# Two-layer trunk of feed-forward, convolution-attention mixer and layer-norm blocks

A Trainium2 kernel in Tile, and a series of changes to it. Each change is traced through the code, then its result is given.

The kernel runs two layers, each made of `ffn`, `mixer` and a second `ffn`, with the activations kept transposed in SBUF as the pair `xh`/`xl` and the residual in `r`. The fp32 projections are formed by `mm3` from three FP32R matmuls on high and low parts, most of them produced by `split` on the scalar and vector engines. In `ffn`, `up_seven` computes two gate and two up tiles over both token halves with seven block products, while `steps` adds the previous chunk's down projection into `r`. All layer norms but the last run as generators (`Norm.run`) that the following code advances, so their work interleaves with the next matmuls. Tile orders all engines through the accesses to each tile, and each tag's `bufs` limits how many of its tiles are live.

## The inputs

The reference program's inputs, by name, type and shape:

~~~text
x: float32 [1, 512, 1024]
meta_tokens: float32 [16, 1024]
ffn1_w_up: float32 [2, 1024, 5632]
ffn1_w_down: float32 [2, 2816, 1024]
mix_w_in: float32 [2, 1024, 4000]
mix_b_gate: float32 [2, 2, 1024]
conv_w: float32 [2, 3, 512]
q_norm_g: float32 [2, 256]
w_uq: float32 [2, 256, 768]
kv_norm_g: float32 [2, 128]
w_ukv: float32 [2, 128, 1024]
w_br_conv: float32 [2, 512, 1024]
w_br_mla: float32 [2, 512, 1024]
w_o: float32 [2, 1024, 1024]
ffn2_w_up: float32 [2, 1024, 5632]
ffn2_w_down: float32 [2, 2816, 1024]
ln_g: float32 [2, 3, 1024]
ln_b: float32 [2, 3, 1024]
~~~

## The kernel

This version passes the check below.

~~~python
from contextlib import ExitStack, contextmanager
import numpy as np
import concourse.bass as bass
import concourse.tile as tile
from concourse import mybir
from concourse.masks import make_identity
from concourse._compat import with_exitstack
F32 = mybir.dt.float32
F32R = mybir.dt.float32r
BF16 = mybir.dt.bfloat16
I32 = mybir.dt.int32
AF = mybir.ActivationFunctionType
ALU = mybir.AluOpType
AX = mybir.AxisListType
P = 128
D = 1024
KD = D // P
KH = KD // 2
SEQ = 512
META = 16
T = SEQ + META
DEPTH = 2
D_FF = 2816
HEADS = 8
NOPE = 64
ROPE = 32
QKD = NOPE + ROPE
ALPHA2 = 2.0 * (2 * DEPTH) ** 0.25
LN_EPS4 = 4.0 * 1e-5
RMS_EPS = 1e-6
NEG = -1e30
SCALE = QKD ** -0.5
FULL = ((0, 256), (256, 272))
TRIM = ((16, 256), (272, 256))
EVEN = {FULL: ((0, 264), (264, 264)), TRIM: TRIM}
CHUNKS = ((0, 2), (2, 4), (4, 6), (6, 7), (7, 9), (9, 11))
FFN_PS, MIX_PS = 4, 6
KTILES = (0, 128, 256, 384, 400)
C_B, C_C, C_H, C_CQ, C_KV, C_KR, C_GA, C_GB = 0, 512, 1024, 1536, 1792, 1920, 1952, 2976
@with_exitstack
def trunk(ctx: ExitStack, tc: tile.TileContext, x, meta, f1_up, f1_dn, w_in, b_gate, conv_w, qn_g, w_uq,
          kvn_g, w_ukv, w_bc, w_bm, w_o, f2_up, f2_dn, ln_g, ln_b, rope, out):
    nc = tc.nc
    V, S, G, PE = nc.vector, nc.scalar, nc.gpsimd, nc.tensor
    const = ctx.enter_context(tc.tile_pool(name="const", bufs=1))
    tp = ctx.enter_context(tc.tile_pool(name="tmp", bufs=9))
    rawp = ctx.enter_context(tc.tile_pool(name="raw", bufs=4))
    wp = ctx.enter_context(tc.tile_pool(name="wp", bufs=4))
    banks = []
    @contextmanager
    def psum_split(n):
        with tc.tile_pool(name="psp", bufs=1, space=bass.MemoryType.PSUM, reuse_waits="tile") as pool:
            banks.append((pool, n))
            yield
            banks.pop()
    def psum():
        pool, n = banks[-1]
        return pool.tile([P, 512], F32, name="ps", bufs=n)
    def psum2():
        pool, n = banks[-1]
        return pool.tile([P, 512], F32, name="pf", bufs=8 - n)
    def tmp(w=272):
        return tp.tile([P, 272], F32, name="t")[:, :w]
    def split(hi, lo, src):
        S.copy(hi, src)
        V.tensor_tensor(lo, src, hi.bitcast(F32), op=ALU.subtract)
    def mm3(ps, lhs, rhs, first, last, more=False):
        PE.matmul(ps, lhsT=lhs[0], rhs=rhs[0], start=first, stop=False, skip_group_check=more)
        PE.matmul(ps, lhsT=lhs[0], rhs=rhs[1], start=False, stop=False, skip_group_check=more)
        PE.matmul(ps, lhsT=lhs[1], rhs=rhs[0], start=False, stop=last, skip_group_check=more)
    def raw_tile(pool=rawp):
        return pool.tile([P, 1024], F32, name="raw")
    def unit(pool=wp, k=8, c=P):
        return [pool.tile([P, 1024], F32R, name=n)[:, :k * c].rearrange("p (k c) -> p k c", c=c)
                for n in ("wh", "wl")]
    def load(src, kc, cols, pool=rawp):
        raw = raw_tile(pool)[:, :kc * cols].rearrange("p (k c) -> p k c", c=cols)
        nc.sync.dma_start(raw, src.rearrange("(k p) c -> p k c", p=P))
        return raw
    def operand(raw, pool=wp):
        u = unit(pool, raw.shape[1], raw.shape[2])
        split(*u, raw)
        return u
    def columns(src, c, pool=wp):
        return operand(load(src[:, c:c + P], KD, P), pool)
    idf = const.tile([P, P], F32, name="idf")
    make_identity(nc, idf)
    idb = const.tile([P, P], BF16, name="idb")
    make_identity(nc, idb)
    ones = const.tile([P, P], F32, name="ones")
    G.memset(ones, 1.0 / D)
    strip = const.tile([P, 256], BF16, name="strip")
    G.memset(strip, 0.0)
    G.affine_select(out=strip, in_=strip, pattern=[[1, 256]], compare_op=ALU.is_ge, fill=NEG, base=-P,
                    channel_multiplier=-1)
    strip2 = const.tile([P, 256], BF16, name="strip2")
    G.memset(strip2, 0.0)
    G.affine_select(out=strip2, in_=strip2, pattern=[[-1, 256]], compare_op=ALU.is_ge, fill=NEG, base=0,
                    channel_multiplier=1)
    lastm = const.tile([P, 16], BF16, name="lastm")
    G.memset(lastm, 0.0)
    G.affine_select(out=lastm, in_=lastm, pattern=[[1, 16]], compare_op=ALU.is_ge, fill=NEG, base=112,
                    channel_multiplier=-1)
    G.affine_select(out=lastm, in_=lastm, pattern=[[0, 16]], compare_op=ALU.is_ge, fill=NEG, base=-112,
                    channel_multiplier=1)
    cosT = const.tile([P, T], F32, name="cosT")
    sinT = const.tile([P, T], F32, name="sinT")
    prm = const.tile([P, 160], F32, name="prm")
    LG, LB, BG, QG, KG, CW = 0, 48, 96, 128, 132, 134
    def col(i):
        return prm[:, i:i + 1]
    xh = const.tile([P, KD, T], F32R, name="xh")
    xl = const.tile([P, KD, T], F32R, name="xl")
    r = const.tile([P, KD, T], F32, name="r")
    def tokens_in(xt, c0):
        for k in range(KD):
            ps = psum()[:, :256]
            for i in range(2):
                PE.transpose(ps[:, i * P:(i + 1) * P], xt[i][:, k * P:(k + 1) * P], idf)
            split(xh[:, k, c0:c0 + 256], xl[:, k, c0:c0 + 256], ps)
            yield
    def load_tokens(pool, i0):
        xt = [raw_tile(pool) for _ in range(2)]
        for i in range(2):
            nc.sync.dma_start(xt[i], x[0, (i0 + i) * P:(i0 + i + 1) * P, :])
        return xt
    with tc.tile_pool(name="xload", bufs=1, reuse_waits="tile") as xp, psum_split(4):
        mt = xp.tile([META, D], F32, name="mt")
        xt = load_tokens(rawp, 0)
        nc.sync.dma_start(mt, meta)
        for _ in tokens_in(xt, META):
            pass
        pm = psum()
        for k in range(KD):
            PE.transpose(pm[:, k * META:(k + 1) * META], mt[:, k * P:(k + 1) * P], idf[0:META, 0:META])
        split(xh[:, :, 0:META], xl[:, :, 0:META], pm[:, 0:KD * META].rearrange("p (k c) -> p k c", c=META))
    def rest_in(pool):
        xt = load_tokens(pool, 2)
        pa, pb = tmp(P), tmp(P)[0:32]
        G.memset(pb, 0.0)
        for dst, src in ((pa[0:48], ln_g.rearrange("l s (m p) -> (l s m) p", p=P)),
                         (pa[48:96], ln_b.rearrange("l s (m p) -> (l s m) p", p=P)),
                         (pa[96:128], b_gate.rearrange("l s (m p) -> (l s m) p", p=P)),
                         (pb[0:4], qn_g.rearrange("l (m p) -> (l m) p", p=P)), (pb[4:6], kvn_g),
                         (pb[6:30], conv_w.rearrange("l s (m p) -> (l s m) p", p=P)),
                         (cosT, rope[0]), (sinT, rope[1])):
            nc.gpsimd.dma_start(dst, src)
        yield
        yield from tokens_in(xt, META + 256)
        ps = psum()
        PE.transpose(ps[:, 0:P], pa, idf)
        PE.transpose(ps[:, P:P + 32], pb, idf[0:32, 0:32])
        V.tensor_copy(prm[:, 0:160], ps[:, 0:160])
        V.tensor_scalar(prm[:, BG:BG + 32], prm[:, BG:BG + 32], 0.5, None, op0=ALU.mult)
        for m in range(KD):
            V.tensor_tensor(r[:, m, :], xh[:, m, :].bitcast(F32), xl[:, m, :].bitcast(F32), op=ALU.add)
            if m % 4 == 3:
                yield
    TOKENS = {256: (128, 2), 272: (68, 4)}
    def small(n, nt):
        return tp.tile([P, 8], F32, name="sm", bufs=8)[0:n, 0:nt]
    def token_sums(ps, at, parts, n, nt):
        for i in range(nt):
            for j, a in enumerate(parts):
                PE.matmul(ps[0:n, at + 2 * i:at + 2 * i + 2], lhsT=a[:, i * n:(i + 1) * n], rhs=ones[:, 0:2],
                          start=j == 0, stop=j == len(parts) - 1)
        return ps[0:n, at:at + 2 * nt].rearrange("p (i c) -> p i c", c=2)[:, :, 0]
    def spread(c, n, nt, act, ps):
        ps = ps[:, :n * nt]
        for i in range(nt):
            dg = tmp(n)[0:n]
            if act:
                S.activation(dg, idf[0:n, 0:n], AF.Copy, scale=c[:, i:i + 1])
            else:
                V.tensor_scalar(dg, idf[0:n, 0:n], c[:, i:i + 1], None, op0=ALU.mult)
            PE.matmul(ps[:, i * n:(i + 1) * n], lhsT=ones[0:n, :], rhs=dg, start=True, stop=True)
        return ps
    def rsqrt(v, n, nt, by=float(D)):
        y, t, u = small(n, nt), small(n, nt), small(n, nt)
        V.tensor_scalar(y.bitcast(I32), v.bitcast(I32), 1, None, op0=ALU.logical_shift_right)
        V.tensor_scalar(y.bitcast(I32), y.bitcast(I32), -1.0, float(0x5f3759df), op0=ALU.mult, op1=ALU.add)
        V.tensor_tensor(t, y, y, op=ALU.mult)
        V.scalar_tensor_tensor(t, t, -0.5, v, op0=ALU.mult, op1=ALU.mult)
        V.scalar_tensor_tensor(y, t, 1.5, y, op0=ALU.add, op1=ALU.mult)
        V.tensor_tensor(t, y, y, op=ALU.mult)
        V.scalar_tensor_tensor(t, t, 0.375, v, op0=ALU.mult, op1=ALU.mult)
        V.scalar_tensor_tensor(u, t, -1.25, t, op0=ALU.add, op1=ALU.mult)
        V.tensor_scalar(u, u, by / 0.375, 1.875 * by, op0=ALU.mult, op1=ALU.add)
        V.tensor_tensor(y, u, y, op=ALU.mult)
        return y
    class Norm:
        def __init__(self, idx, pool):
            self.idx, self.pool, self.sums, self.y = idx, pool, {}, {}
        def sums_tile(self, i, w):
            return self.pool.tile([P, 272], F32, name=("rs", "rq")[i], bufs=1)[:, :w]
        def shift_by(self, q0, w, i):
            ps = psum()[:, :w]
            PE.matmul(ps, lhsT=ones, rhs=r[:, 0, q0:q0 + w], start=True, stop=True)
            s = self.sums_tile(i, w)
            V.tensor_scalar(s, ps, float(KD), None, op0=ALU.mult)
            return s
        def add(self, m, q0, w):
            rm = r[:, m, q0:q0 + w]
            sq = tmp(w)
            S.activation(sq, rm, AF.Square)
            if m == 0:
                self.sums[q0] = (rm, sq)
            else:
                s, q = self.sums[q0]
                if m == 1:
                    self.sums[q0] = [self.sums_tile(i, w) for i in range(2)]
                s2, q2 = self.sums[q0]
                V.tensor_tensor(s2, s, rm, op=ALU.add)
                G.tensor_tensor(q2, q, sq, op=ALU.add)
        def run(self, q0, w):
            idx = self.idx
            n, nt = TOKENS[w]
            s, q = self.sums[q0]
            ps = psum2()
            mean = token_sums(ps, 0, (s,), n, nt)
            ex2 = token_sums(ps, 2 * nt, (q,), n, nt)
            mu, mud, v = small(n, nt), small(n, nt), small(n, nt)
            V.tensor_copy(mu, mean)
            V.tensor_scalar(mud, mean, float(D), None, op0=ALU.mult)
            V.tensor_tensor(v, mu, mu, op=ALU.mult)
            V.scalar_tensor_tensor(v, ex2, LN_EPS4, v, op0=ALU.add, op1=ALU.subtract)
            y = rsqrt(v, n, nt)
            yield
            mean = tmp(w)
            S.copy(mean, spread(mud, n, nt, True, psum2()))
            for m in range(KD):
                rm = r[:, m, q0:q0 + w]
                G.tensor_tensor(rm, rm, mean, op=ALU.subtract)
            yield
            y = spread(y, n, nt, False, psum2())
            yield
            for m in range(KD):
                rm = r[:, m, q0:q0 + w]
                hi, lo = [t[:, m, q0:q0 + w] for t in (xh, xl)]
                g, b = [col(i + idx * KD + m) for i in (LG, LB)]
                V.scalar_tensor_tensor(rm, rm, g, y, op0=ALU.mult, op1=ALU.mult)
                if idx % 3:
                    S.activation(rm, rm, AF.Identity, bias=b)
                    split(hi, lo, rm)
                else:
                    S.activation(hi, rm, AF.Identity, bias=b)
                    V.scalar_tensor_tensor(lo, rm, b, hi.bitcast(F32), op0=ALU.add, op1=ALU.subtract)
                yield
    def add_x(m, q0, w, eng):
        rm = r[:, m, q0:q0 + w]
        eng.tensor_tensor(rm, xh[:, m, q0:q0 + w].bitcast(F32), xl[:, m, q0:q0 + w].bitcast(F32), op=ALU.add)
        return rm
    def project(ps, u, nk, rhs, q0, w):
        for k in range(nk):
            mm3(ps, (u[0][:, k, :], u[1][:, k, :]), (rhs[0][:, k, q0:q0 + w], rhs[1][:, k, q0:q0 + w]),
                k == 0, k == nk - 1)
    def combos(hv, th, tl):
        (qa, w), (qb, _) = hv
        for k in range(KH):
            a1, b1, a2, b2 = [r[:, m, q:q + w] for m in (k, KH + k) for q in (qa, qb)]
            t1, t2, t3, nt4 = [tmp(w) for _ in range(4)]
            for i, (t, x1, x2) in enumerate(((t1, b1, a1), (t2, b2, t1), (t3, b2, b1), (nt4, a2, t2))):
                G.tensor_tensor(t, x1, x2, op=ALU.subtract)
                split(th[:, i, k, :w], tl[:, i, k, :w], t)
    def up_start(hp, dp, w_up, hv, pending, th, tl):
        def half(i, p, pool):
            c = i * D_FF + 2 * p * P
            return [operand(load(w_up[k * 512:(k + 1) * 512, c:c + 256], KH, 256), pool) for k in range(2)]
        def product(o, j, q0, w):
            ps = psum()[:, :w]
            for k in range(KD):
                mm3(ps, [t[:, k % KH, j * P:(j + 1) * P] for t in o[k // KH]], [t[:, k, q0:q0 + w] for t in (xh, xl)],
                    k == 0, k == KD - 1)
            return ps
        hs = [[hp.tile([P, T], F32R, name=n) for n in ("hh", "hl")] for _ in range(4)]
        def silu(o, j, m, q0, w):
            ps = product(o, j, q0, w)
            sg[m, q0] = tmp(w)
            S.activation(sg[m, q0], ps, AF.Silu)
        def times(o, j, m, q0, w):
            ps = product(o, j, q0, w)
            hh, hl = [t[:, q0:q0 + w] for t in hs[m]]
            t = sg.pop((m, q0))
            V.tensor_tensor(t, t, ps, op=ALU.mult)
            split(hh, hl, t)
        sg = {}
        def step(part):
            if part == 0:
                next(pending, None)
        g0, u0, g1 = half(0, 0, wp), half(1, 0, wp), half(0, 1, dp)
        for part, (q0, w) in enumerate(hv):
            for j in range(2):
                silu(g0, j, j, q0, w)
                step(part)
                times(u0, j, j, q0, w)
                step(part)
            if part == 0:
                for _ in pending:
                    pass
            for j in range(2):
                silu(g1, j, 2 + j, q0, w)
        combos(EVEN[hv], th, tl)
        u1 = half(1, 1, wp)
        for q0, w in hv:
            for j in range(2):
                times(u1, j, 2 + j, q0, w)
        return hs
    def up_seven(hp, fp, w_up, f, hv, mid, th, tl):
        (qa, w), (qb, _) = hv
        g1, u2, u1, g2 = [load(w_up[k * 512:(k + 1) * 512, c:c + 256], KH, 256, pool)
                          for k, c, pool in ((0, f * P, rawp), (1, D_FF + f * P, fp), (0, D_FF + f * P, rawp),
                                             (1, f * P, rawp))]
        x1a, x2a, x2b = [[t[:, k0:k0 + KH, q:q + w] for t in (xh, xl)] for k0, q in ((0, qa), (KH, qa), (KH, qb))]
        t1, t2, t3, nt4 = [[t[:, i, :, :w] for t in (th, tl)] for i in range(4)]
        def product(ps, u, xs, first):
            for j in range(2):
                for k in range(KH):
                    mm3(ps[j], [t[:, k, j * P:(j + 1) * P] for t in u], [t[:, k, :] for t in xs],
                        first and k == 0, k == KH - 1, not first)
        def pair():
            return [psum()[:, :w] for _ in range(2)]
        hs = [[hp.tile([P, T], F32R, name=n) for n in ("hh", "hl")] for _ in range(2)]
        m1, u2s, u3s, sg = [[tmp(w) for _ in range(2)] for _ in range(4)]
        pa, pb = pair(), pair()
        product(pa, operand(g1), x1a, True)
        for j in range(2):
            S.copy(m1[j], pa[j])
        s1 = raw_tile(fp).rearrange("p (k c) -> p k c", c=256)
        V.tensor_tensor(s1, u1, u2, op=ALU.add)
        V.tensor_tensor(u1, g1, u1, op=ALU.subtract)
        V.tensor_tensor(g1, s1, g1, op=ALU.subtract)
        product(pb, operand(g1), t2, True)
        for j in range(2):
            V.tensor_tensor(u2s[j], pb[j], m1[j], op=ALU.add)
        mid[0]()
        if mid[2]:
            mid[1]()
        product(pa, operand(g2), x2a, False)
        V.tensor_tensor(g2, g2, g1, op=ALU.subtract)
        for j in range(2):
            S.activation(sg[j], pa[j], AF.Silu)
        product(pb, operand(u1), t3, False)
        for j in range(2):
            V.tensor_tensor(u3s[j], pb[j], m1[j], op=ALU.add)
        product(pb, operand(u2), nt4, False)
        for j in range(2):
            hh, hl = hs[j]
            V.tensor_tensor(m1[j], pb[j], m1[j], op=ALU.add)
            V.tensor_tensor(sg[j], sg[j], m1[j], op=ALU.mult)
            split(hh[:, qa:qa + w], hl[:, qa:qa + w], sg[j])
        if mid[2]:
            mid[2](hs)
        pc = pair()
        product(pc, operand(s1), t1, True)
        if mid[2]:
            mid[3]()
        for j in range(2):
            V.tensor_tensor(u3s[j], pc[j], u3s[j], op=ALU.add)
        if not mid[2]:
            mid[1]()
        product(pc, operand(g2), x2b, False)
        if mid[2]:
            mid[3]()
        for j in range(2):
            hh, hl = hs[j]
            V.tensor_tensor(u2s[j], pc[j], u2s[j], op=ALU.add)
            S.activation(u2s[j], u2s[j], AF.Silu)
            V.tensor_tensor(u2s[j], u2s[j], u3s[j], op=ALU.mult)
            split(hh[:, qb:qb + w], hl[:, qb:qb + w], u2s[j])
        return hs
    def ffn(l, w_up, w_dn, idx, hv, pending, tail=None):
        with tc.tile_pool(name="ffn_t", bufs=1, reuse_waits="tile") as ttp, \
                tc.tile_pool(name="ffn_h", bufs=8, reuse_waits="tile") as hp, \
                tc.tile_pool(name="ffn_w", bufs=2, reuse_waits="tile") as dp, psum_split(FFN_PS):
            th, tl = [ttp.tile([P, 4, KH, 264], F32R, name=n) for n in ("th", "tl")]
            norm = Norm(idx, dp)
            down = tail(dp) if tail else down_features(hv, norm)
            def weights(ci, mp, pool):
                f0, f1 = [2 * c for c in CHUNKS[ci]]
                return load(w_dn[f0 * P:f1 * P, mp * 256:(mp + 1) * 256], f1 - f0, 256, pool)
            def by_tile(u, n):
                return [[t[:, k, :] for t in u] for k in range(n)]
            def steps(ci, hs, mps):
                def step(_=None):
                    for mp in mps:
                        u = by_tile(operand(weights(ci, mp, rawp), dp), len(hs))
                        for part in range(2):
                            down(ci, hs, mp, u, part)
                return step
            def last_units():
                for mp in range(4):
                    raw = weights(last, mp, dp)
                    if mp < 2:
                        ds.append(by_tile(operand(raw, dp), 4))
                    else:
                        ds.append([])
                        for k in range(0, 4, 2):
                            u = [hp.tile([P, T], F32R, name=n)[:, :512].rearrange("p (k c) -> p k c", c=256)
                                 for n in ("hh", "hl")]
                            split(*u, raw[:, k:k + 2, :])
                            ds[mp] += by_tile(u, 2)
            def down_last(hs, part):
                for mp in range(4):
                    down(last, hs, mp, ds[mp], part)
            def early(now):
                last_units()
                down_last(ready + now, 0)
            ds, last = [], len(CHUNKS) - 1
            hs = up_start(hp, dp, w_up, hv, pending if l or idx else pending(dp), th, tl)
            prev = hs
            for ci, (p0, p1) in enumerate(CHUNKS[1:], 1):
                ready = []
                for p in range(p0, p1):
                    mps = ((0, 1), (2, 3)) if p1 - p0 == 1 else ((0,), (1,)) if p == p0 else ((2,), (3,))
                    mid = [steps(ci - 1, prev, mp) for mp in mps] + ([early, down.step] if p == 10 else [None])
                    ready += up_seven(hp, dp, w_up, 2 * p, EVEN[hv], mid, th, tl)
                prev = ready
            if tail:
                down.close()
            down_last(prev, 1)
            return down.end()
    def down_features(hv, norm):
        def down(ci, hs, mp, u, part):
            q0, w = hv[part]
            n = len(hs)
            for j in range(2):
                m = 2 * mp + j
                final = ci == len(CHUNKS) - 1
                ps = psum()[:, :w] if final else psum2()[:, :w]
                for k in range(n):
                    mm3(ps, [t[:, j * P:(j + 1) * P] for t in u[k]], [t[:, q0:q0 + w] for t in hs[k]],
                        k == 0, k == n - 1)
                if ci == 0:
                    rm = r[:, m, q0:q0 + w]
                    V.scalar_tensor_tensor(rm, rm, ALPHA2, ps, op0=ALU.mult, op1=ALU.add)
                    if m == 0:
                        shifts[part] = norm.shift_by(q0, w, part)
                    G.tensor_tensor(rm, rm, shifts[part], op=ALU.subtract)
                else:
                    rm = r[:, m, q0:q0 + w]
                    V.tensor_tensor(rm, rm, ps, op=ALU.add)
                if final:
                    norm.add(m, q0, w)
                    if part:
                        if m:
                            step()
                        if m > 5:
                            step()
        def step():
            if "run" not in state:
                state["run"] = norm.run(*hv[0])
            next(state["run"], None)
        def end():
            return norm.run(*hv[1])
        state = {}
        shifts = {}
        down.step, down.end = step, end
        return down
    def down_tokens(l):
        rt = r.rearrange("p k t -> p (k t)")[:, 0:4 * D].rearrange("p (i d) -> p i d", d=D)
        def make(dp):
            state = {}
            def down(ci, hs, mp, u, part):
                last = ci == len(CHUNKS) - 1
                if ci == 0 and mp == 0 and part == 0:
                    for i in range(4):
                        t0 = META + i * P
                        for half in range(2):
                            ps = psum2()
                            for kk in range(4):
                                k = half * 4 + kk
                                xf = tmp(P)
                                V.tensor_tensor(xf, xh[:, k, t0:t0 + P].bitcast(F32),
                                                xl[:, k, t0:t0 + P].bitcast(F32), op=ALU.add)
                                PE.transpose(ps[:, kk * P:(kk + 1) * P], xf, idf)
                            S.activation(rt[:, i, half * 512:(half + 1) * 512], ps, AF.Copy, scale=ALPHA2)
                for i in (2 * part, 2 * part + 1):
                    ps = psum()[:, :256] if last else psum2()[:, :256]
                    t0 = META + i * P
                    n = len(hs)
                    for k in range(n):
                        mm3(ps, [t[:, t0:t0 + P] for t in hs[k]], u[k], k == 0, k == n - 1)
                    rm = rt[:, i, mp * 256:(mp + 1) * 256]
                    V.tensor_tensor(rm, rm, ps, op=ALU.add)
                    if last and mp % 2:
                        c = mp // 2
                        if c == 0:
                            state[i] = dp.tile([P, 2, 6], F32, name="st", bufs=4)
                        V.bn_stats(state[i][:, c, :], rt[:, i, c * 512:(c + 1) * 512])
                        if c == 1 and part:
                            end(i)
            def close():
                gb = state["gb"] = [wp.tile([P, D], F32R, name=n).bitcast(F32) for n in ("wh", "wl")]
                for t, p in zip(gb, (ln_g, ln_b)):
                    nc.gpsimd.dma_start(t, p[l, 2:3, :].partition_broadcast(P))
                for i in range(2):
                    end(i)
            def end(i):
                gb = state["gb"]
                mv = dp.tile([P, 2], F32, name="mv", bufs=2)
                V.bn_aggr(mv, state[i])
                v, nb = small(P, 1), small(P, 1)
                V.tensor_scalar(v, mv[:, 1:2], LN_EPS4, None, op0=ALU.add)
                y = rsqrt(v, P, 1, 1.0)
                V.tensor_scalar(nb, mv[:, 0:1], y, -1.0, op0=ALU.mult, op1=ALU.mult)
                for c in range(2):
                    cs = slice(c * 512, (c + 1) * 512)
                    rc = rt[:, i, cs]
                    S.activation(rc, rc, AF.Identity, scale=y, bias=nb)
                    V.tensor_tensor(rc, rc, gb[0][:, cs], op=ALU.mult)
                    V.tensor_tensor(rc, rc, gb[1][:, cs], op=ALU.add)
                    nc.sync.dma_start(out[0, i * P:(i + 1) * P, cs], rc)
            down.close, down.step, down.end = close, lambda: None, lambda: None
            return down
        return make
    def mixer(l, hv, pending):
        wi = w_in[l]
        with tc.tile_pool(name="mix_y", bufs=1, reuse_waits="tile") as yp, psum_split(MIX_PS):
            yc = [yp.tile([P, 4, T], F32R, name=f"yc{i}") for i in range(2)]
            ym = [yp.tile([P, 4, T], F32R, name=f"ym{i}") for i in range(2)]
            with tc.tile_pool(name="att", bufs=1, reuse_waits="tile") as ap:
                attention(l, hv, wi, ap, yc, ym, pending)
            with tc.tile_pool(name="mrg", bufs=1, reuse_waits="tile") as mp_:
                return merge(l, hv, wi, yp, mp_, yc, ym)
    def gate(l, hv, wi, i, m2, dst, ps_of):
        for j in range(2):
            u = columns(wi, (C_GA, C_GB)[i] + (m2 + j) * P)
            for q0, w in hv:
                ps = ps_of()[:, :w]
                project(ps, u, KD, (xh, xl), q0, w)
                S.activation(dst(m2 + j, q0, w), ps, AF.Tanh, bias=col(BG + (l * 2 + i) * KD + m2 + j), scale=0.5)
    def attention(l, hv, wi, ap, yc, ym, pending):
        ukv = columns(wi, C_KV)
        raw = load(wi[:, C_KR - 96:C_KR + 32], KD, P)
        ukr = unit()
        for d0, d1, s0 in ((0, 64, 0), (64, 80, 112), (80, 96, 96), (96, 128, 96)):
            split(ukr[0][:, :, d0:d1], ukr[1][:, :, d0:d1], raw[:, :, s0:s0 + d1 - d0])
        ckn = [ap.tile([P, T], F32R, name=f"ckn{i}") for i in range(2)]
        cqn = [ap.tile([P, 2, T], F32R, name=f"cqn{i}") for i in range(2)]
        cs_of = {}
        def conv_c(j, uc, part):
            if part == 0:
                cs_of[j] = [ap.tile([P, T + 2], F32, name=n, bufs=1) for n in ("cs", "u")]
            q0, w = FULL[part]
            ps = psum2()[:, :w]
            project(ps, uc, KD, (xh, xl), q0, w)
            S.copy(cs_of[j][0][:, q0:q0 + w], ps)
        def conv_h(j, uh, part):
            cs, u = cs_of[j]
            q0, w = FULL[part]
            if part == 0:
                G.memset(u[:, 0:2], 0.0)
            ps = psum2()[:, :w]
            project(ps, uh, KD, (xh, xl), q0, w)
            V.tensor_tensor(u[:, 2 + q0:2 + q0 + w], cs[:, q0:q0 + w], ps, op=ALU.mult)
        def conv(j):
            if j:
                for step, c in ((conv_c, C_C), (conv_h, C_H)):
                    uu = columns(wi, c + j * P)
                    for part in range(2):
                        step(j, uu, part)
            cs, u = cs_of[j]
            s0 = hv[0][0]
            cw = [col(CW + (l * 3 + i) * 4 + j) for i in range(3)]
            S.activation(cs[:, s0:T], u[:, s0:T], AF.Copy, scale=cw[0])
            for i in (1, 2):
                V.scalar_tensor_tensor(cs[:, s0:T], u[:, s0 + i:T + i], cw[i], cs[:, s0:T], op0=ALU.mult,
                                       op1=ALU.add)
            ub = columns(wi, C_B + j * P)
            for q0, w in hv:
                ps = psum2()[:, :w]
                project(ps, ub, KD, (xh, xl), q0, w)
                V.tensor_tensor(cs[:, q0:q0 + w], cs[:, q0:q0 + w], ps, op=ALU.mult)
                split(yc[0][:, j, q0:q0 + w], yc[1][:, j, q0:q0 + w], cs[:, q0:q0 + w])
        kt = [[ap.tile([P, T], F32R, name=f"kt{i}{j}") for j in range(2)] for i in range(2)]
        zt = [ap.tile([P, 5, P], BF16, name="zt0")] * 2
        for i in range(2):
            G.memset(zt[i], 0.0)
            G.memset(kt[i][0][96:97, :].bitcast(F32), -1.0)
            G.memset(kt[i][1][96:97, :].bitcast(F32), 0.0)
        with tc.tile_pool(name="low", bufs=1, reuse_waits="tile") as lp, \
                tc.tile_pool(name="low_w", bufs=2, reuse_waits="tile") as lwp:
            ckv, krot = [lp.tile([P, T], F32, name=n) for n in ("ckv", "krot")]
            cq = [lp.tile([P, T], F32, name=f"cq{i}") for i in range(2)]
            ucq = [columns(wi, C_CQ + j * P) for j in range(2)]
            def first(part):
                q0, w = FULL[part]
                n, nt = TOKENS[w]
                ps = psum()[:, :w]
                project(ps, ukv, KD, (xh, xl), q0, w)
                S.copy(ckv[:, q0:q0 + w], ps)
                sk = tmp(w)
                S.activation(sk, ps, AF.Square)
                step(part)
                ps = psum()[:, :w]
                project(ps, ukr, KD, (xh, xl), q0, w)
                step(part)
                a, b = tmp(w), tmp(w)
                V.tensor_tensor(a[64:96], ps[96:128], cosT[96:128, q0:q0 + w], op=ALU.mult)
                V.tensor_tensor(b[64:96], ps[64:96], sinT[64:96, q0:q0 + w], op=ALU.mult)
                V.tensor_tensor(krot[64:96, q0:q0 + w], a[64:96], b[64:96], op=ALU.add)
                sq = []
                for j in range(2):
                    ps = psum()[:, :w]
                    project(ps, ucq[j], KD, (xh, xl), q0, w)
                    S.copy(cq[j][:, q0:q0 + w], ps)
                    t = tmp(w)
                    S.activation(t, ps, AF.Square)
                    sq.append(t)
                for _ in range(KD + 1):
                    step(part)
                return sk, sq
            def step(part):
                if part == 0:
                    next(pending, None)
            def second(part, sk, sq):
                n, nt = TOKENS[FULL[part][1]]
                v = small(n, 2 * nt)
                for i, (parts, mul) in enumerate((((sk,), 8.0), (sq, 4.0))):
                    V.tensor_scalar(v[:, i * nt:(i + 1) * nt], token_sums(psum(), 0, parts, n, nt), mul, RMS_EPS,
                                    op0=ALU.mult, op1=ALU.add)
                return rsqrt(v, n, 2 * nt)
            def third(part, res):
                q0, w = FULL[part]
                n, nt = TOKENS[w]
                for i, of in enumerate((((ckv, KG + l, ckn[0], ckn[1]),),
                                        [(cq[j], QG + 2 * l + j, cqn[0][:, j], cqn[1][:, j]) for j in range(2)])):
                    y = spread(res[:, i * nt:(i + 1) * nt], n, nt, False, psum())
                    for c, gi, hi, lo in of:
                        c = c[:, q0:q0 + w]
                        V.scalar_tensor_tensor(c, c, col(gi), y, op0=ALU.mult, op1=ALU.mult)
                        split(hi[:, q0:q0 + w], lo[:, q0:q0 + w], c)
            sums = first(0)
            uc, uh = [columns(wi, c, lwp) for c in (C_C, C_H)]
            conv_c(0, uc, 0)
            conv_h(0, uh, 0)
            res = second(0, *sums)
            sums = first(1)
            third(0, res)
            res = second(1, *sums)
            conv_c(0, uc, 1)
            conv_h(0, uh, 1)
            third(1, res)
            for i in range(2):
                split(kt[i][0][64:96, :], kt[i][1][64:96, :], krot[64:96, :])
        heads(l, hv, wi, ckn, cqn, kt, zt, ym, conv)
    def heads(l, hv, wi, *args):
        with tc.tile_pool(name="hds", bufs=1, reuse_waits="tile") as ap:
            heads_in(l, hv, wi, ap, *args)
    def heads_in(l, hv, wi, ap, ckn, cqn, kt, zt, ym, conv):
        qt = [[ap.tile([P, T], F32R, name=f"qt{i}{j}") for j in range(2)] for i in range(2)]
        for i in range(2):
            G.memset(qt[i][1][96:97, :].bitcast(F32), 0.0)
        def group_weights(g):
            r1 = raw_tile()[:, 0:512]
            r2 = raw_tile()[:, 0:768].rearrange("p (k c) -> p k c", c=384)
            nc.sync.dma_start(r1, w_ukv[l][:, g * 512:(g + 1) * 512])
            nc.sync.dma_start(r2, w_uq[l][:, g * 384:(g + 1) * 384].rearrange("(k p) c -> p k c", p=P))
            ua, ub = unit(), unit()
            kv = r1.rearrange("p (h t c) -> p t h c", t=2, c=64)
            split(*[t[:, 0:4, :].rearrange("p a b -> p (a b)").rearrange("p (t h c) -> p t h c", t=2, c=64)
                    for t in ua], kv)
            for k in range(2):
                q4 = r2[:, k].rearrange("p (h c) -> p h c", c=96)
                split(*[t[:, 4 + 2 * k:6 + 2 * k, :].rearrange("p a b -> p (a b)").rearrange("p (h c) -> p h c", c=64)
                        for t in ua], q4[:, :, 0:64])
                for d, d0, d1, s0 in ((0, 0, 32, 64), (1, 0, 16, 80), (1, 16, 32, 64)):
                    split(*[t[:, 2 * k + d, :].rearrange("p (h c) -> p h c", c=32)[:, :, d0:d1] for t in ub],
                          q4[:, :, s0:s0 + d1 - d0])
            return ua, ub
        def values(ua):
            hi, lo = [ap.tile([P, 5, 2, 192], F32R, name=n) for n in ("vh", "vl")]
            G.memset(hi[:, :, :, 64:128].bitcast(F32), 1.0)
            G.memset(lo[:, :, :, 64:128].bitcast(F32), 0.0)
            rhs = [t[:, 2:4, :].rearrange("p a b -> p (a b)") for t in ua]
            for i, k0 in enumerate(KTILES):
                ps = psum()[:, :256]
                mm3(ps, (ckn[0][:, k0:k0 + P], ckn[1][:, k0:k0 + P]), rhs, True, True)
                p4 = ps.rearrange("p (a b c) -> p a b c", a=2, b=2)
                for b in range(2):
                    split(hi[:, i, :, b * P:b * P + 64], lo[:, i, :, b * P:b * P + 64], p4[:, :, b, :])
            return hi, lo
        def rotary(ub):
            qr = [ap.tile([P, T], F32R, name=n) for n in ("qrh", "qrl")]
            for q0, w in hv:
                p = [psum()[:, :w] for _ in range(2)]
                for d in range(2):
                    for k in range(2):
                        mm3(p[d], [t[:, 2 * k + d, :] for t in ub], [t[:, k, q0:q0 + w] for t in cqn], k == 0, k == 1)
                a, b = tmp(w), tmp(w)
                V.tensor_tensor(a, p[0], cosT[:, q0:q0 + w], op=ALU.mult)
                V.tensor_tensor(b, p[1], sinT[:, q0:q0 + w], op=ALU.mult)
                V.tensor_tensor(a, a, b, op=ALU.add)
                split(qr[0][:, q0:q0 + w], qr[1][:, q0:q0 + w], a)
            return qr
        def pair_prep(ua, qr, pr):
            b0 = pr % 2
            for q0, w in FULL:
                ps = psum()[:, :w]
                mm3(ps, [t[:, b0, :] for t in ua], [t[:, q0:q0 + w] for t in ckn], True, True)
                for b in range(2):
                    split(kt[b][0][0:64, q0:q0 + w], kt[b][1][0:64, q0:q0 + w], ps[b * 64:b * 64 + 64])
            for q0, w in hv:
                ps = psum()[:, :w]
                for k in range(2):
                    mm3(ps, [t[:, 4 + 2 * k + b0, :] for t in ua], [t[:, k, q0:q0 + w] for t in cqn], k == 0, k == 1)
                for b in range(2):
                    split(qt[b][0][0:64, q0:q0 + w], qt[b][1][0:64, q0:q0 + w], ps[b * 64:b * 64 + 64])
            s0 = hv[0][0]
            for b in range(2):
                row = 32 * (2 * b0 + b)
                for i in range(2):
                    nc.gpsimd.dma_start(qt[b][i][64:96, s0:T], qr[i][row:row + 32, s0:T])
        starts = (16, 144, 272, 400) if hv is TRIM else (0, 128, 256, 384, 400)
        def maxima(b):
            q, k, z = qt[b], kt[b], zt[b]
            for i, s in enumerate(starts):
                lhs = q[0][0:96, s:s + P]
                n = s + P
                parts = [(0, max(n, 256))] if n <= 512 else [(0, 256), (256, 272)]
                mx = ap.tile([P, 2], F32, name="mx", bufs=6)
                for pi, (k0, w) in enumerate(parts):
                    ps = psum()[:, :w]
                    m0 = max(s, k0) - k0
                    masked = k0 + w > s
                    PE.matmul(ps, lhsT=lhs, rhs=k[0][0:96, k0:k0 + w], start=True, stop=not masked)
                    if masked:
                        PE.matmul(ps[:, m0:w], lhsT=idb, rhs=strip2[:, 0:w - m0], start=False, stop=True)
                    V.reduce_max(z[:, i, 96:97] if len(parts) == 1 else mx[:, pi:pi + 1], ps, axis=AX.X)
                if len(parts) == 2:
                    V.tensor_tensor(z[:, i, 96:97], mx[:, 0:1], mx[:, 1:2], op=ALU.max)
            for q0, w in hv:
                ps = psum()[:, :w]
                a = q0
                for i, s in enumerate(starts):
                    e = min(q0 + w, s + P)
                    if a < e and a >= s:
                        PE.matmul(ps[:, a - q0:e - q0], lhsT=z[:, i, :], rhs=idb[:, a - s:e - s], start=True, stop=True)
                        a = e
                S.copy(q[0][96:97, q0:q0 + w], ps[96:97])
        def scores(b, vals, pr):
            q, k = qt[b], kt[b]
            vh, vl = vals
            res = {}
            for q0, w in hv:
                py = psum()[:, :w]
                todo = []
                for i, k0 in enumerate(KTILES):
                    first = 512 if i == 4 else k0
                    if first < q0 + w:
                        c0 = max(0, first - q0)
                        todo.append((i, k0, c0 if w - c0 <= 64 else 0))
                for n, (i, k0, c0) in enumerate(todo):
                    ww, qs = w - c0, q0 + c0
                    ps = psum()[:, :ww]
                    nm = 16 if i == 4 else min(ww, P - (qs - k0))
                    ksl, qsl = slice(k0, k0 + P), slice(qs, qs + ww)
                    PE.matmul(ps, lhsT=k[0][0:97, ksl], rhs=q[1][0:97, qsl], start=True, stop=False)
                    PE.matmul(ps, lhsT=k[1][0:97, ksl], rhs=q[0][0:97, qsl], start=False, stop=False)
                    PE.matmul(ps, lhsT=k[0][0:97, ksl], rhs=q[0][0:97, qsl], start=False, stop=nm <= 0)
                    if nm > 0:
                        m = lastm if i == 4 else strip[:, P + qs - k0:P + qs - k0 + nm]
                        PE.matmul(ps[:, 0:nm], lhsT=idb, rhs=m, start=False, stop=True)
                    pf = tmp(ww)
                    S.activation(pf, ps, AF.Exp, scale=SCALE)
                    p = [ap.tile([P, 272], F32R, name=nm_, bufs=3)[:, :ww] for nm_ in ("ph", "pl")]
                    split(*p, pf)
                    v0 = b * 64
                    mm3(py[:, c0:w], (vh[:, i, pr % 2, v0:v0 + P], vl[:, i, pr % 2, v0:v0 + P]), p, n == 0,
                        n == len(todo) - 1)
                res[q0] = py
            return res
        def normal(pr, pys):
            for q0, w in hv:
                a, b = pys[0][q0], pys[1][q0]
                d = tmp(w)
                S.copy(d[0:64], a[64:128])
                S.copy(d[64:128], b[0:64])
                V.reciprocal(d, d)
                V.tensor_tensor(d[0:64], a[0:64], d[0:64], op=ALU.mult)
                V.tensor_tensor(d[64:128], b[64:128], d[64:128], op=ALU.mult)
                split(ym[0][:, pr, q0:q0 + w], ym[1][:, pr, q0:q0 + w], d)
        def gate_a(m2):
            gate(l, hv, wi, 0, m2, lambda m, q0, w: r[:, m, q0:q0 + w], psum2)
        conv(0)
        for pr in range(4):
            if pr % 2 == 0:
                ua, ub = group_weights(pr // 2)
                vals = values(ua)
                qr = rotary(ub)
            pair_prep(ua, qr, pr)
            for b in range(2):
                maxima(b)
            pys = [scores(b, vals, pr) for b in range(2)]
            normal(pr, pys)
            gate_a(2 * pr)
            if pr < 3:
                conv(pr + 1)
    def merge(l, hv, wi, yp, mp_, yc, ym):
        mg = [mp_.tile([P, KD, T], F32R, name=f"mg{i}") for i in range(2)]
        norm = Norm(l * 3 + 1, mp_)
        for m2 in range(0, KD, 2):
            tb = {}
            def hold(m, q0, w):
                tb[m, q0] = tmp(w)
                return tb[m, q0]
            gate(l, hv, wi, 1, m2, hold, psum)
            for i, (wbr, y) in enumerate(((w_bc, yc), (w_bm, ym))):
                ub = operand(load(wbr[l][:, m2 * P:(m2 + 2) * P], 4, 256))
                for j in range(2):
                    m = m2 + j
                    for q0, w in hv:
                        ps = psum()[:, :w]
                        project(ps, [t[:, :, j * P:(j + 1) * P] for t in ub], 4, y, q0, w)
                        th = r[:, m, q0:q0 + w] if i == 0 else tb[m, q0]
                        V.scalar_tensor_tensor(th, th, 1.0, ps, op0=ALU.add, op1=ALU.mult)
                        if i == 1:
                            V.tensor_tensor(th, th, r[:, m, q0:q0 + w], op=ALU.add)
                            split(mg[0][:, m, q0:q0 + w], mg[1][:, m, q0:q0 + w], th)
        for i, (q0, w) in enumerate(hv):
            rm = add_x(0, q0, w, G)
            s = norm.shift_by(q0, w, i)
            V.tensor_scalar(s, s, ALPHA2, None, op0=ALU.mult)
            for m in range(KD):
                if m:
                    rm = add_x(m, q0, w, G)
                V.scalar_tensor_tensor(rm, rm, ALPHA2, s, op0=ALU.mult, op1=ALU.subtract)
        def proj_o(m, u, q0, w):
            ps = psum()[:, :w]
            project(ps, u, KD, mg, q0, w)
            rm = r[:, m, q0:q0 + w]
            V.tensor_tensor(rm, rm, ps, op=ALU.add)
            norm.add(m, q0, w)
        units = []
        for m in range(KD):
            raw = load(w_o[l][:, m * P:(m + 1) * P], KD, P)
            if m < 4:
                u = operand(raw)
            else:
                t = yp.tile([P, 4, T], F32R, name=("yc0", "yc1", "ym0", "ym1")[m - 4]).rearrange("p a b -> p (a b)")
                u = [t[:, i * D:(i + 1) * D].rearrange("p (k c) -> p k c", c=P) for i in range(2)]
                split(*u, raw)
            units.append(u)
            proj_o(m, u, *hv[0])
        run = None
        for m in range(KD):
            proj_o(m, units[m], *hv[1])
            run = run or norm.run(*hv[0])
            for _ in range((1, 1, 0, 2, 2, 2, 2, 1)[m]):
                next(run, None)
        return norm.run(*hv[1])
    pending = rest_in
    for l in range(DEPTH):
        last = l == DEPTH - 1
        hv = TRIM if last else FULL
        pending = ffn(l, f1_up[l], f1_dn[l], l * 3, FULL, pending)
        pending = mixer(l, hv, pending)
        pending = ffn(l, f2_up[l], f2_dn[l], l * 3 + 2, hv, pending, down_tokens(l) if last else None)
_INS = ['x', 'meta_tokens', 'ffn1_w_up', 'ffn1_w_down', 'mix_w_in', 'mix_b_gate', 'conv_w', 'q_norm_g', 'w_uq',
        'kv_norm_g', 'w_ukv', 'w_br_conv', 'w_br_mla', 'w_o', 'ffn2_w_up', 'ffn2_w_down', 'ln_g', 'ln_b']
def _rope_rows():
    f = np.float32
    inv = (f(1.0) / (f(10000.0) ** (np.arange(0, ROPE, 2, dtype=f) / f(ROPE)))).astype(f)
    ang = (np.arange(T, dtype=f)[:, None] * inv[None, :]).astype(f)
    c, s = np.cos(ang).astype(f).T, np.sin(ang).astype(f).T
    return np.ascontiguousarray(np.stack([np.tile(np.concatenate([c, c]), (4, 1)),
                                          np.tile(np.concatenate([-s, s]), (4, 1))]))
def kernel(**inputs):
    import concourse.bacc as _bacc
    from concourse.bass_utils import run_bass_kernel_spmd as _run
    nc = _bacc.Bacc("TRN2", target_bir_lowering=False, num_devices=1)
    arrays, args = {}, []
    named = [(n, np.ascontiguousarray(inputs[n])) for n in _INS] + [("rope", _rope_rows())]
    for name, a in named:
        arrays[f"in_{name}_dram"] = a
        args.append(nc.dram_tensor(f"in_{name}_dram", a.shape, mybir.dt.from_np(a.dtype), kind="ExternalInput").ap())
    args.append(nc.dram_tensor("out_0_dram", (1, SEQ, D), F32, kind="ExternalOutput").ap())
    with tile.TileContext(nc) as tc:
        trunk(tc, *args)
    r = _run(nc, [arrays], core_ids=[0])
    return r.results[0]["out_0_dram"]
~~~

## The check

Each version is built for the chip and then run in the instruction-level simulator with its race detector on. The run must end, and the outputs must be finite and agree with the reference within bounds. A version can fail by a data race (a PSUM bank conflict among them), a semaphore race, a deadlock, NaN or inf, wrong values, a read of memory that it has not written, or a refusal by the build. The simulator fills memory that was never written with NaN and refuses most reads of bytes that still belong to an earlier tile. Tile gives a tile its slot at its first write; tiles of one tag take their slots in the order in which the code first writes them, while other ready work may be reordered; a deadlock over slots is found when the kernel is built.

## Change 1, to the kernel above

~~~diff
--- before.py
+++ after.py
@@ -34,7 +34,7 @@
 TRIM = ((16, 256), (272, 256))
 EVEN = {FULL: ((0, 264), (264, 264)), TRIM: TRIM}
 CHUNKS = ((0, 2), (2, 4), (4, 6), (6, 7), (7, 9), (9, 11))
-FFN_PS, MIX_PS = 4, 6
+FFN_SCR, MIX_SCR = (4, 14), (6, 9)
 KTILES = (0, 128, 256, 384, 400)
 C_B, C_C, C_H, C_CQ, C_KV, C_KR, C_GA, C_GB = 0, 512, 1024, 1536, 1792, 1920, 1952, 2976
 @with_exitstack
@@ -43,16 +43,18 @@
     nc = tc.nc
     V, S, G, PE = nc.vector, nc.scalar, nc.gpsimd, nc.tensor
     const = ctx.enter_context(tc.tile_pool(name="const", bufs=1))
-    tp = ctx.enter_context(tc.tile_pool(name="tmp", bufs=9))
     rawp = ctx.enter_context(tc.tile_pool(name="raw", bufs=4))
     wp = ctx.enter_context(tc.tile_pool(name="wp", bufs=4))
-    banks = []
+    banks, tps = [], []
     @contextmanager
-    def psum_split(n):
-        with tc.tile_pool(name="psp", bufs=1, space=bass.MemoryType.PSUM, reuse_waits="tile") as pool:
+    def scratch(n, t):
+        with tc.tile_pool(name="psp", bufs=1, space=bass.MemoryType.PSUM, reuse_waits="tile") as pool, \
+                tc.tile_pool(name="tmp", bufs=t, reuse_waits="tile") as tp:
             banks.append((pool, n))
+            tps.append(tp)
             yield
             banks.pop()
+            tps.pop()
     def psum():
         pool, n = banks[-1]
         return pool.tile([P, 512], F32, name="ps", bufs=n)
@@ -60,7 +62,7 @@
         pool, n = banks[-1]
         return pool.tile([P, 512], F32, name="pf", bufs=8 - n)
     def tmp(w=272):
-        return tp.tile([P, 272], F32, name="t")[:, :w]
+        return tps[-1].tile([P, 272], F32, name="t")[:, :w]
     def split(hi, lo, src):
         S.copy(hi, src)
         V.tensor_tensor(lo, src, hi.bitcast(F32), op=ALU.subtract)
@@ -103,8 +105,6 @@
                     channel_multiplier=-1)
     G.affine_select(out=lastm, in_=lastm, pattern=[[0, 16]], compare_op=ALU.is_ge, fill=NEG, base=-112,
                     channel_multiplier=1)
-    cosT = const.tile([P, T], F32, name="cosT")
-    sinT = const.tile([P, T], F32, name="sinT")
     prm = const.tile([P, 160], F32, name="prm")
     LG, LB, BG, QG, KG, CW = 0, 48, 96, 128, 132, 134
     def col(i):
@@ -124,7 +124,7 @@
         for i in range(2):
             nc.sync.dma_start(xt[i], x[0, (i0 + i) * P:(i0 + i + 1) * P, :])
         return xt
-    with tc.tile_pool(name="xload", bufs=1, reuse_waits="tile") as xp, psum_split(4):
+    with tc.tile_pool(name="xload", bufs=1, reuse_waits="tile") as xp, scratch(4, 1):
         mt = xp.tile([META, D], F32, name="mt")
         xt = load_tokens(rawp, 0)
         nc.sync.dma_start(mt, meta)
@@ -142,8 +142,7 @@
                          (pa[48:96], ln_b.rearrange("l s (m p) -> (l s m) p", p=P)),
                          (pa[96:128], b_gate.rearrange("l s (m p) -> (l s m) p", p=P)),
                          (pb[0:4], qn_g.rearrange("l (m p) -> (l m) p", p=P)), (pb[4:6], kvn_g),
-                         (pb[6:30], conv_w.rearrange("l s (m p) -> (l s m) p", p=P)),
-                         (cosT, rope[0]), (sinT, rope[1])):
+                         (pb[6:30], conv_w.rearrange("l s (m p) -> (l s m) p", p=P))):
             nc.gpsimd.dma_start(dst, src)
         yield
         yield from tokens_in(xt, META + 256)
@@ -158,7 +157,7 @@
                 yield
     TOKENS = {256: (128, 2), 272: (68, 4)}
     def small(n, nt):
-        return tp.tile([P, 8], F32, name="sm", bufs=8)[0:n, 0:nt]
+        return tps[-1].tile([P, 8], F32, name="sm", bufs=8)[0:n, 0:nt]
     def token_sums(ps, at, parts, n, nt):
         for i in range(nt):
             for j, a in enumerate(parts):
@@ -371,7 +370,8 @@
     def ffn(l, w_up, w_dn, idx, hv, pending, tail=None):
         with tc.tile_pool(name="ffn_t", bufs=1, reuse_waits="tile") as ttp, \
                 tc.tile_pool(name="ffn_h", bufs=8, reuse_waits="tile") as hp, \
-                tc.tile_pool(name="ffn_w", bufs=2, reuse_waits="tile") as dp, psum_split(FFN_PS):
+                tc.tile_pool(name="ffn_w", bufs=2, reuse_waits="tile") as dp, \
+                scratch(*FFN_SCR):
             th, tl = [ttp.tile([P, 4, KH, 264], F32R, name=n) for n in ("th", "tl")]
             norm = Norm(idx, dp)
             down = tail(dp) if tail else down_features(hv, norm)
@@ -515,7 +515,7 @@
         return make
     def mixer(l, hv, pending):
         wi = w_in[l]
-        with tc.tile_pool(name="mix_y", bufs=1, reuse_waits="tile") as yp, psum_split(MIX_PS):
+        with tc.tile_pool(name="mix_y", bufs=1, reuse_waits="tile") as yp, scratch(*MIX_SCR):
             yc = [yp.tile([P, 4, T], F32R, name=f"yc{i}") for i in range(2)]
             ym = [yp.tile([P, 4, T], F32R, name=f"ym{i}") for i in range(2)]
             with tc.tile_pool(name="att", bufs=1, reuse_waits="tile") as ap:
@@ -535,6 +535,9 @@
         ukr = unit()
         for d0, d1, s0 in ((0, 64, 0), (64, 80, 112), (80, 96, 96), (96, 128, 96)):
             split(ukr[0][:, :, d0:d1], ukr[1][:, :, d0:d1], raw[:, :, s0:s0 + d1 - d0])
+        cosT, sinT = [ap.tile([P, T], F32, name=n) for n in ("cosT", "sinT")]
+        nc.gpsimd.dma_start(cosT, rope[0])
+        nc.gpsimd.dma_start(sinT, rope[1])
         ckn = [ap.tile([P, T], F32R, name=f"ckn{i}") for i in range(2)]
         cqn = [ap.tile([P, 2, T], F32R, name=f"cqn{i}") for i in range(2)]
         cs_of = {}
@@ -643,11 +646,11 @@
             third(1, res)
             for i in range(2):
                 split(kt[i][0][64:96, :], kt[i][1][64:96, :], krot[64:96, :])
-        heads(l, hv, wi, ckn, cqn, kt, zt, ym, conv)
+        heads(l, hv, wi, ckn, cqn, kt, zt, ym, conv, cosT, sinT)
     def heads(l, hv, wi, *args):
         with tc.tile_pool(name="hds", bufs=1, reuse_waits="tile") as ap:
             heads_in(l, hv, wi, ap, *args)
-    def heads_in(l, hv, wi, ap, ckn, cqn, kt, zt, ym, conv):
+    def heads_in(l, hv, wi, ap, ckn, cqn, kt, zt, ym, conv, cosT, sinT):
         qt = [[ap.tile([P, T], F32R, name=f"qt{i}{j}") for j in range(2)] for i in range(2)]
         for i in range(2):
             G.memset(qt[i][1][96:97, :].bitcast(F32), 0.0)
~~~

The change gives each phase its own `tmp` pool through `scratch`, with 14 slots in `ffn` and 9 in `mixer`, and loads `cosT` and `sinT` inside `attention`. Two things are to be checked: whether every `tmp` and `small` tile, those of the `pending` generators included, has its last use inside the scope that made it, and whether each phase's pools together fit in SBUF.

`tmp` and `small` take `tps[-1]` when they are called. `return down.end()` and `return norm.run(*hv[1])` hand out generators whose bodies have not begun, so their `small`, `dg` and `mean` tiles are made in the next phase. `Norm.run` yields 3 + 8 = 11 times. `first(0)` advances it 2 + 9 = 11 times, past the last feature tile; `up_start` drains it, and `rest_in` too, with `for _ in pending:`. The part-0 runs get 11 steps in `ffn` and in `merge`. The sums they read lie in `dp` or `mp_`. Every scratch tile therefore ends in its own scope.

Per partition, `const` now takes 53,664 bytes, `raw` 16,384 and `wp` 32,768: 102,816 together. `ffn` adds 33,792 + 33,792 + 26,752 and 14 × 1,088 + 256, giving 212,640. `mixer` peaks in `heads` with 33,792 + 10,048 + 30,912 + 34,752 on top, 212,320. The Trainium skill's SBUF page leaves about 208 KiB, 212,992 bytes, so both fit. `ap` stays open across `heads`, so `rotary` reads live tables.

Verdict: it passes the check.

Result: the version passed the check.

## Change 2, to the kernel above

~~~diff
--- before.py
+++ after.py
@@ -348,8 +348,7 @@
             V.tensor_tensor(m1[j], pb[j], m1[j], op=ALU.add)
             V.tensor_tensor(sg[j], sg[j], m1[j], op=ALU.mult)
             split(hh[:, qa:qa + w], hl[:, qa:qa + w], sg[j])
-        if mid[2]:
-            mid[2](hs)
+        (mid[2] or mid[1])(hs)
         pc = pair()
         product(pc, operand(s1), t1, True)
         if mid[2]:
~~~

The change replaces the guarded `mid[2](hs)` in `up_seven` with `(mid[2] or mid[1])(hs)` and leaves the rest of the function as it was. Two things are to be checked: whether `step` accepts the `hs` argument and still multiplies the `prev` tiles it was built with, and whether `down` adds each product of a chunk to its accumulator exactly once.

The inner function is declared `def step(_=None)`, so a call with `hs` is legal. The argument is dropped: `down(ci, hs, mp, u, part)` uses the `hs` that `steps(ci - 1, prev, mp)` received, which is `prev`. The first place holds.

`mid` ends in `[early, down.step]` only for `p == 10`. For p = 2 to 9 `mid[2]` is `None`, so `(mid[2] or mid[1])(hs)` calls `mid[1]`. After the first `pc` product the remaining lines `if not mid[2]:` and `mid[1]()` call the same step again. Each call reloads the weights and runs `down` for both parts.

At p = 2 this is chunk 0 with mp = 1. In a feature-major `ffn`, `r` for m = 2 and 3 passes twice through `V.scalar_tensor_tensor(rm, rm, ALPHA2, ps, op0=ALU.mult, op1=ALU.add)`, so the residual is scaled by 8 instead of 2.83. Later chunks add their product twice; nine of the 24 chunk and mp blocks are affected. The layer norm cannot cancel an error confined to some features, and the last `ffn` repeats the doubling in `rt`, from which `out` is written.

Verdict: it gives wrong values.

Result: the version gave wrong values.

~~~text
output 0 (1, 512, 1024): relative error 1.300e+00 (under 2e-2 is asked for); farthest at (0, 310, 784): 3.9886887073516846 for -2.315924882888794
~~~

## Change 3, on top of change 1

~~~diff
--- before.py
+++ after.py
@@ -347,16 +347,13 @@
             V.tensor_tensor(m1[j], pb[j], m1[j], op=ALU.add)
             V.tensor_tensor(sg[j], sg[j], m1[j], op=ALU.mult)
             split(hh[:, qa:qa + w], hl[:, qa:qa + w], sg[j])
-        if mid[2]:
-            mid[2](hs)
+        (mid[2] or mid[1])(hs)
         pc = pair()
         product(pc, operand(s1), t1, True)
         if mid[2]:
             mid[3]()
         for j in range(2):
             V.tensor_tensor(u3s[j], pc[j], u3s[j], op=ALU.add)
-        if not mid[2]:
-            mid[1]()
         product(pc, operand(g2), x2b, False)
         if mid[2]:
             mid[3]()
~~~

The change moves the `mid[1]` call of pairs without `mid[2]` from after the first `pc` product to before `pc` is made, passing it `hs`. Two things are to be checked: whether the `raw` and `ffn_w` slots that the moved step needs can be released at that point, and whether each step still runs once, on the `prev` tiles it was built with.

A pair loads `g1`, `u1` and `g2` into the four `rawp` slots, and `u2` into `dp`, where `s1` takes the second `raw` slot. At the new call `g1` has had its last reader in `V.tensor_tensor(g2, g2, g1, op=ALU.subtract)`, and `u1` and `u2` in their `operand` calls. Only `g2` still needs a `rawp` slot; the step needs one, or two in turn at p = 6. Its `wh`/`wl` in `dp` wait only for matmuls issued earlier. Between the old and new positions no `rawp` or `dp` tile is first written, so those orders are unchanged. Chunk `ci - 1` is never the last, so the step uses `pf` banks, and the `psum()` in `shift_by` belongs to mp 0, which is always in `mid[0]`.

`def step(_=None)` ignores `hs` and multiplies the `prev` given to `steps`. For p = 2 to 9 `mid[2]` is `None`, so the new line is the only `mid[1]` call. At p = 10 `mid[1]` runs under the first `if mid[2]`, and the new line calls `early(hs)`. All 20 blocks of chunks 0 to 4 reach `down` once.

Verdict: it passes the check.

Result: the version passed the check.

## Change 4, to the kernel above

~~~diff
--- before.py
+++ after.py
@@ -356,8 +356,6 @@
             mid[3]()
         for j in range(2):
             V.tensor_tensor(u3s[j], pc[j], u3s[j], op=ALU.add)
-        if not mid[2]:
-            mid[1]()
         product(pc, operand(g2), x2b, False)
         if mid[2]:
             mid[3]()
@@ -365,8 +363,9 @@
             hh, hl = hs[j]
             V.tensor_tensor(u2s[j], pc[j], u2s[j], op=ALU.add)
             S.activation(u2s[j], u2s[j], AF.Silu)
-            V.tensor_tensor(u2s[j], u2s[j], u3s[j], op=ALU.mult)
-            split(hh[:, qb:qb + w], hl[:, qb:qb + w], u2s[j])
+            sb = tmp(w)
+            V.tensor_tensor(sb, u2s[j], u3s[j], op=ALU.mult)
+            split(hh[:, qb:qb + w], hl[:, qb:qb + w], sb)
         return hs
     def ffn(l, w_up, w_dn, idx, hv, pending, tail=None):
         with tc.tile_pool(name="ffn_t", bufs=1, reuse_waits="tile") as ttp, \
~~~

The change removes the `if not mid[2]` call of `mid[1]` from `up_seven` and writes the last gated product to a new tile `sb` instead of `u2s[j]`. Two things are to be checked: whether the nine-slot `t` ring has a releasable slot when `sb` is first written, and whether every `mp` block of each chunk still reaches `down`.

`up_seven` makes eight `t` tiles: two each of `m1`, `u2s`, `u3s` and `sg`. `m1` is last read by `V.tensor_tensor(sg[j], sg[j], m1[j], op=ALU.mult)` and `sg` by the `split` into `hh[:, qa:qa + w]`, both before `pc` is made. When `sb` is first written, this pair needs only the four `u2s` and `u3s` slots of nine. `sb` then holds the same product that `split` read before, so the first place holds.

`mid[1]` has two call sites in `up_seven`. One stands under `if mid[2]:`, and the other is the pair of lines removed. `mid[2]` is `early` only for `p == 10` and `None` for p = 2 to 9, so in those eight pairs `mid[1]` never runs. That loses mp 1 and 3 of chunks 0, 1 and 3, mp 2 and 3 of chunk 2, and mp 1 of chunk 4: nine of 24 blocks.

In a feature-major `ffn`, chunk 0's loss also leaves `r` for m = 2, 3, 6 and 7 without the `ALPHA2` scaling and the shift. In the last `ffn`, `rt` lacks those products, and `end` normalizes these incomplete rows into `out`.

Verdict: it gives wrong values.

Result: the version gave wrong values.

~~~text
output 0 (1, 512, 1024): relative error 1.298e+00 (under 2e-2 is asked for); farthest at (0, 362, 669): -2.312628746032715 for 3.8943841457366943
~~~
